# A change to a kernel

A Trainium2 kernel in raw Bass. Each change is traced through the code before it is run; then its result is given, and at the end why.

## The inputs

From the reference program:

~~~python
D_MODEL = 1024
BATCH = 1
SEQ = 256
DEPTH = 2
CHUNK = 64
Q_BLOCK = 128
PLE_DIM = 256
MLA_HEADS = 4
MLA_NOPE = 64
MLA_ROPE = 32
MLA_V = 64
MLA_Q_RANK = 192
MLA_KV_RANK = 128
ROPE_THETA = 10000.0
DIFF_HEADS = 4
DIFF_QK = 64
DIFF_V = 2 * DIFF_QK
SB_HEADS = 4
SB_D = 64
REL_BUCKETS = 32
REL_MAX_DIST = 128
N_EXPERTS = 16
N_GROUPS = 4
EXPERTS_PER_GROUP = N_EXPERTS // N_GROUPS
TOP_K = 2
D_EXPERT = 512
MLA_IN = MLA_Q_RANK + MLA_KV_RANK + MLA_ROPE
DIFF_IN = 2 * DIFF_HEADS * 2 * DIFF_QK + DIFF_HEADS * DIFF_V
SB_IN = 3 * SB_HEADS * SB_D
D_IN = MLA_IN + DIFF_IN + SB_IN
D_MIX = MLA_HEADS * MLA_V + DIFF_HEADS * DIFF_V + SB_HEADS * SB_D
DEEPNORM_ALPHA = (2 * DEPTH) ** 0.25
DEEPNORM_BETA = (8 * DEPTH) ** -0.25
EPS = 1e-5
NEG_INF = -1e30
N_META = 16
GRID_W = 64
BLOCK = 128
FRONT_PAD = BLOCK - N_META
EPS_2 = 1e-6
D_FF = 4 * D_MODEL
A_HEADS = 4
A_DK = 128
A_DV = 128
A_CHUNK = 64
A_CONV = 5
A_QKW = A_HEADS * A_DK
A_VW = A_HEADS * A_DV
B_HEADS = 8
B_KV = 2
def setup_inputs(seed=0):
    out = dict(first_inputs(seed))
    for name, value in second_inputs(seed + 1).items():
        if name != "x":
            out[name + "_2"] = value
    return out
def setup_inputs(seed=0):
    import zlib
    import numpy as np
    out = dict(_drawn_inputs(seed))
    spreads = {}
    factors = {'mla_q_norm': 8.0,
     'mla_kv_norm': 4.355,
     'attn_norm_g_2': 3.746,
     'a_out_norm_g_2': 6.909,
     'b_q_norm_g_2': 8.0,
     'b_k_norm_g_2': 8.0,
     'b_sink_2': 8.0,
     'c_q_norm_g_2': 8.0,
     'c_k_norm_g_2': 8.0}
    for name, (base, spread) in spreads.items():
        noise = np.random.default_rng([zlib.crc32(name.encode()), seed]).standard_normal(out[name].shape)
        drawn = base * np.exp(spread * noise) if base else spread * noise
        out[name] = __import__('jax').numpy.asarray(drawn.astype(out[name].dtype))
    for name, factor in factors.items():
        out[name] = (out[name] * factor).astype(out[name].dtype)
    return out
~~~

## The kernel

This version passes the check below. Parts that the changes do not touch are left out, as marked.

~~~python
import concourse.bass as bass
from concourse import mybir
from contextlib import ExitStack
import numpy as np
import math
F32 = mybir.dt.float32
F32R = mybir.dt.float32r
I32 = mybir.dt.int32
ALU = mybir.AluOpType
ACT = mybir.ActivationFunctionType
AX = mybir.AxisListType
P = 128
DM = 1024
KC = DM // P
S = 256
# ... lines 16 to 127 left out
def program(nc, A, out):
    ctx = ExitStack()
    with ctx:
# ... lines 131 to 137 left out
        ps = ctx.enter_context(nc.psum_tensor("ps", [P, 8, 512], F32))
# ... lines 139 to 397 left out
        kk_mm, row_in, row_mm, dec_arg, dec_exp, u_init, t_mm, t_ev = (sem(n) for n in (
            "kk_mm", "row_in", "row_mm", "dec_arg", "dec_exp", "u_init", "t_mm", "t_ev"))
# ... lines 400 to 419 left out
        dve_chain = sem("dve_chain")
# ... lines 421 to 432 left out
        s_mm, s_ready, s_exp = sem("s_mm"), sem("s_ready"), sem("s_exp")
# ... lines 434 to 643 left out
                    ff_load(L, 0, 1, 0)
                else:
                    sp.wait_ge(f2_mm, 8 * 8)
                    ff_load(L, 0, 1, 0)
                    ff_load(L, 1, 0, 1)
                    ff_load(L, 1, 1, 1)
                    sp.wait_ge(c_mm, NT2)
                    ff_load(L, 0, 0, 0)
                    for half in range(2):
                        sp.wait_ge(c_mm, NCG - 1 + half)
                        sp.dma_start(slot(4 + half, KC), cols_of("w_out_c", half * 512, 512)).then_inc(slot_full[4 + half], 16)
                with sp.Fori(1, FF_TURNS) as i:
                    for d in range(2):
                        sp.wait_ge(f1_mm, i * 8 + (32 * L + 4 * d - 4))
                        ff_load(L, i * 2 + d, 0, d)
                        sp.wait_ge(f2_mm, i * 16 + (64 * L + 8 * d - 8))
                        ff_load(L, i * 2 + d, 1, d)
                if L == 0:
                    sp.wait_ge(f1_mm, 4 * 7)
                    sp.dma_start(slot(0, KC), cols_of("w_qkv_c", C_QW, 2 * C_KVW)).then_inc(slot_full[0], 16)
            for half in range(2):
                for t in range(NT):
                    if t == 0:
                        sp.wait_ge(res_ev, KC * DEPTH + half + 1)
                    else:
                        sp.wait_ge(out_ready, half + 1)
                    c = slice(half * 512, half * 512 + 512)
                    sp.dma_start(out[t * P:(t + 1) * P, c], h[:, t, c]).then_inc(out_done, 16)
            sp.wait_ge(out_done, 16 * 2 * NT)
        @block.gpsimd
        def _(pool):
            pool.memset(eps2, EPS2)
            pool.memset(eps1, EPS)
            pool.memset(ones[:, :], 1.0).then_inc(setup_done, 1)
        @block.tensor
        def _(pe):
            def mm(o, lhsT, rhs, a, z):
                return pe.matmul(o, lhsT, rhs, start=a, stop=z)
            def turn_tile(src, t):
                for g in (2 * t, 2 * t + 1):
                    c0 = 4 * (g % 2)
                    for j in range(4):
                        ins = pe.transpose(ps[:, g, j * P:(j + 1) * P], src[:, t, (c0 + j) * P:(c0 + j + 1) * P], ident)
                    ins.then_inc(hT_mm, 1)
            def to_feature_major(src, n):
                for t in range(NT):
                    turn_tile(src, t)
                pe.wait_ge(hT_ev, 4 * (n + 1))
            def stay_busy(bank, count):
                for _ in range(count):
                    mm(ps[:, bank, :], ident, consts[:, 0:512], True, True)
            def normed_tile(n, t):
                pe.wait_ge(xhat_ready, NT * n + t + 1)
                turn_tile(h, t)
            def normed_chunk_in(n, t, c):
                pe.wait_ge((xT_act, xT_dve)[c // 4], KC * n + 4 * t + c % 4 + 1)
            pe.wait_ge(const_load, 16)
            pe.wait_ge(setup_done, 1)
            pe.wait_ge(h_load, 16)
            for l in range(DEPTH):
                if l > 0:
                    normed_tile(2 * l - 1, 0)
                else:
                    to_feature_major(h, 0)
                def project(first, end):
                    for i in range(first, end):
                        s, j, t, n = U_GROUPS[i]
                        if l > 0 and i == 1:
                            normed_tile(2 * l - 1, 1)
                        if i == 0 or U_GROUPS[i - 1][0] != s:
                            pe.wait_ge(slot_full[s], full(l, s))
                        if i >= 2:
                            pe.wait_ge(u_ev, NU * l + i - 1)
                        b = 6 + i % 2
                        w = ring[:, s * SLOT_W:s * SLOT_W + KC * W_COLS[s][1]].rearrange("p (k n) -> p k n", k=KC)
                        for k in range(KC):
                            if l > 0 and i < NT:
                                normed_chunk_in(2 * l - 1, i, k)
                            if j is None:
                                ins = mm(ps[:, b, 0:n], hT[:, k, t * P:(t + 1) * P], w[:, k, 0:n], k == 0, k == KC - 1)
                            else:
                                ins = mm(ps[:, b, 0:S], w[:, k, j * P:(j + 1) * P], hT[:, k, :], k == 0, k == KC - 1)
                        ins.then_inc(u_mm, 1)
                def turn_latents():
                    pe.wait_ge(mla_norm, l + 1)
                    for t in range(NT):
                        pe.transpose(ps[:, 0, t * P:(t + 1) * P], cqn[:, t, 0:P], ident)
                        pe.transpose(ps[0:MLA_QR - P, 0, S + t * P:S + (t + 1) * P], cqn[:, t, P:MLA_QR], ident)
                        ins = pe.transpose(ps[:, 1, t * P:(t + 1) * P], ckn[:, t, :], ident)
                    ins.then_inc(cT_mm, 1)
                def expand_latents():
                    pe.wait_ge(cT_ev, 3 * (l + 1))
                    pe.wait_ge(mla_load, 48 * (l + 1))
                    o = KC * MLA_IN
                    for t in range(NT):
                        mm(ps[:, t, 0:384], cqT[:, 0, t * P:(t + 1) * P], ring[:, o:o + 384], True, False)
                        mm(ps[:, t, 0:384], cqT[0:MLA_QR - P, 1, t * P:(t + 1) * P], ring[0:MLA_QR - P, o + 384:o + 768], False, True).then_inc(mq_mm, 1)
                    for t in range(NT):
                        mm(ps[:, 2 + t, :], ckT[:, t * P:(t + 1) * P], ring[:, o + 768:o + 1280], True, True).then_inc(mq_mm, 1)
                def turn_heads():
                    pe.wait_ge(mla_q, l + 1)
                    for t in range(NT):
                        for hd in range(MLA_H):
                            ins = pe.transpose(ps[0:MLA_QK, 4 + t, hd * P:(hd + 1) * P], qr[:, t, hd, :], ident)
                        ins.then_inc(qkT_mm, 1)
                    pe.wait_ge(mla_kv, l + 1)
                    for t in range(NT):
                        for hd in range(MLA_H):
                            ins = pe.transpose(ps[0:MLA_QK, 2 + t, hd * P:(hd + 1) * P], kr[:, t, hd, :], ident)
                        ins.then_inc(qkT_mm, 1)
                def latent_scores():
                    pe.wait_ge(qkT_ev, 4 * (l + 1))
                    for t in range(NT):
                        w = P * (t + 1)
                        for hd in range(MLA_H):
                            b, c = (0, hd * P) if t == 0 else (1 + hd // 2, (hd % 2) * S)
                            ins = mm(ps[:, b, c:c + w], qT[0:MLA_QK, hd, t * P:(t + 1) * P], kT[0:MLA_QK, hd, 0:w], True, True)
                        ins.then_inc(s_mm, 1)
                def turn_probs(t, src, banks):
                    for b in range(t + 1):
                        for hd in range(4):
                            ins = pe.transpose(ps[:, banks[b], hd * P:(hd + 1) * P], src[:, hd, b * P:(b + 1) * P], ident)
# ... lines 766 to 796 left out
                                r = slice(64 * (hd % 2), 64 * (hd % 2) + 64)
                                q, k = qk[r, 8 + pair, :], qk[r, 10 + pair, :]
                                ins = mm(ps[:, hd, part * S:S + part * P], k[:, part * P:part * P + P], q[:, part * P:], True, True)
                    ins.then_inc(z_mm, 1)
                def stick_sums():
                    pe.wait_ge(z_sp, l + 1)
                    for hd in range(SB_H):
                        mm(ps[:, hd, 0:384], C("tri_ge"), zt[:, hd, :], True, False)
                        ins = mm(ps[:, hd, P:S], ones[:, :], zt[:, hd, S:384], False, True)
                    ins.then_inc(z_sum, 1)
                def stick_weigh():
                    pe.wait_ge(u_ev, NU * (l + 1))
                    pe.wait_ge(z_exp, l + 1)
                    for t in range(NT):
                        for hd in range(SB_H):
                            c = slice(hd * SB_D, (hd + 1) * SB_D)
                            o = ps[:, SB_O_BANK[l][t], c]
                            ins = mm(o, zm[:, hd, t * P:(t + 1) * P], sv[:, 0, c], True, t == 0)
                            if t == 1:
                                ins = mm(o, zm[:, hd, S:384], sv[:, 1, c], False, True)
                        ins.then_inc(sbo_mm, 1)
                project(0, 5)
                turn_latents()
                project(5, 6)
                expand_latents()
                project(6, 8)
                turn_heads()
                project(8, 9)
                latent_scores()
                project(9, 11)
                latent_turn()
                if l > 0:
                    pe.wait_ge(u_ev, NU * l + U_LAST[2])
                    pe.wait_ge(s_ready, 4 * l + 2)
                    diff_scores(0)
                project(11, 12)
                if l > 0:
                    pe.wait_ge(s_ready, 4 * l + 3)
                    pe.wait_ge(pT_ev, 4 * l + 2)
                    diff_scores(1)
                latent_weigh()
                project(12, 15)
                pe.wait_ge(o_ev, 4 * l + 2)
                if l > 0:
                    pe.wait_ge(s_ready, 4 * l + 4)
                pe.wait_ge(u_ev, NU * l + U_LAST[4])
                stick_scores()
                project(15, 16)
                if l > 0:
                    diff_turn(0)
                    stick_sums()
                    pe.wait_ge(pT_ev, 4 * l + 3)
                    diff_turn(1)
                    project(16, 17)
                    pe.wait_ge(pT_ev, 4 * l + 4)
                    diff_weigh(0)
                    diff_weigh(1)
                    project(17, 18)
                    stick_weigh()
                else:
                    stick_sums()
                    project(16, 17)
                    diff_scores(0)
                    project(17, 18)
                    pe.wait_ge(z_arg, l + 1)
                    diff_scores(1)
                    stick_weigh()
                    for t in range(NT):
                        diff_turn(t)
                        pe.wait_ge(pT_ev, 4 * l + 3 + t)
                        diff_weigh(t)
                pe.wait_ge(sbo_ev, 2 * (l + 1))
                pe.wait_ge(prm_used, l + 1)
                for t in range(NT):
                    turn_tile(y, t)
                for t in range(NT):
                    pe.wait_ge(hT_ev, 4 * (l + 1) + 2 * t + 2)
                    pe.wait_ge(yT_ev, 4 * l + 2 * t + 2)
                    for half in range(2):
                        if t == 1 and half == 1:
                            normed_tile(2 * l, 0)
                        for q in range(4):
                            u = 4 * half + q
                            if t == 0:
                                pe.wait_ge(lo_ready, LAYER_UNITS * l + u + 1)
                            hi, lo = wo_hi(u), wo_unit(ring_r, u)
                            for e in range(2):
                                o, k, c = ps[:, 4 + 2 * half + t, :], 2 * q + e, slice(t * P, (t + 1) * P)
                                mm(o, yT_lo[:, k, c], hi[:, e, :], k == 0, False)
                                ins = mm(o, yT_hi[:, k, c], hi[:, e, :], False, False)
                                if t == 1 and e == 1:
                                    ins.then_inc(unit_used, 1)
                                ins = mm(o, yT_hi[:, k, c], lo[:, e, :], False, k == KC - 1)
                        ins.then_inc(mix_mm, 1)
                stay_busy(2, 3)
                normed_tile(2 * l, 1)
                stay_busy(7, 2)
                pe.wait_ge(p_load, 16 * 3 * (l + 1))
                for k in range(KC):
                    normed_chunk_in(2 * l, 1, k)
                    ins = mm(ps[0:NE, 4, 0:S], rw[:, k, :], hT[:, k, :], k == 0, k == KC - 1)
                ins.then_inc(rt_mm, 1)
                for c in range(2):
                    for t in range(NT):
                        ins = pe.transpose(ps[:, 5, c * S + t * P:c * S + (t + 1) * P], p_tok[:, t, c * P:(c + 1) * P], ident)
                ins.then_inc(ppT_mm, 1)
                def turn_scores():
                    pe.wait_ge(rt_ev, l + 1)
                    for t in range(NT):
                        ins = pe.transpose(ps[:, 6, t * NE:(t + 1) * NE], scores_T[:, t * P:(t + 1) * P], ident[0:NE, 0:NE])
                    ins.then_inc(rt_mm, 1)
                def rank():
                    pe.wait_ge(picked_ready, l + 1)
                    pk = picked.rearrange("p (t e) -> p t e", t=NT)
                    mm(ps[:, 7, 0:NE], C("tri_le"), pk[:, 0, :], True, True)
                    for o, own in ((NE, C("tri_le")), (2 * NE, ones[:, :])):
                        mm(ps[:, 7, o:o + NE], ones[:, :], pk[:, 0, :], True, False)
                        ins = mm(ps[:, 7, o:o + NE], own, pk[:, 1, :], False, True)
                    ins.then_inc(rank_mm, 1)
                for half in range(2):
                    if half == 0:
                        pe.wait_ge(hi_ready, LAYER_UNITS * l + HT_UNITS + 2)
                    for q in range(4):
                        u = 4 * half + q
                        pe.wait_ge(lo_ready, LAYER_UNITS * l + PLE_UNIT[u] + 1)
                        for t in range(NT):
                            for e in range(2):
                                k = 2 * q + e
                                mm(ps[:, 2 * half + t, :], hT_hi[:, k, cols(t)], ple_hi(u)[:, e, :], k == 0, False)
                                mm(ps[:, 2 * half + t, :], hT_hi[:, k, cols(t)], ple_unit(ring_r, u)[:, e, :], False, False)
                        if u == 1:
# ... lines 928 to 1002 left out
                        pe.wait_ge(sel_ready, i + R * (PAIRS + 1) + 2)
                        slot_gates(i * 2 + 2)
                        gather(0)
                    pe.wait_ge(tr_ev, i + R * PAIRS + 1)
                    if more:
                        gather(4)
                    pe.wait_ge(ht_ev, i + R * PAIRS + 1)
                    weights_in(i, 2)
                    for half in (1, 0):
                        if more:
                            pe.wait_ge((xg1_ev, xg0_ev)[half], i + R * (PAIRS + 1) + 2)
                        both(4 + half, hidT, lambda n: slot(n, FC)[:, :, half * 512:half * 512 + 512], 2, FC).then_inc(dn_mm, 1)
                def end(R, more):
                    pe.wait_ge(got0_ev, R * (PAIRS + 1) + (PAIRS + 1))
                    pe.wait_ge(got1_ev, R * (PAIRS + 1) + (PAIRS + 1))
                    if more:
                        scatter().then_inc(round_done, 1)
                        pe.wait_ge(gt_ev, R * (PAIRS + 1) + (PAIRS + 1))
                    else:
                        for t in range(NT):
                            for half in range(2):
                                mm(ps[:, 2 * t + half, :], pickT_r[:, t, :], got_hi[:, half * 512:half * 512 + 512], False, False)
                                mm(ps[:, 2 * t + half, :], pickT_r[:, t, :], got_lo[:, half * 512:half * 512 + 512], False, True).then_inc(sum_done, 1)
                        pe.wait_ge(gt_ev, R * (PAIRS + 1) + PAIRS)
                def close():
                    for g in range(4):
                        mm(ps[:, g, :], zeros[:, 0:P], zeros[:, 0:512], False, True).then_inc(sum_done, 1)
                rounds(pe, l, begin, turn, end, ((xg_mm, 2 * PAIRS + 2, 2), (gt_mm, PAIRS + 1, 1), (tr_mm, PAIRS, 0), (gu_mm, NE, 0),
                                                 (ht_mm, PAIRS, 0), (dn_mm, NE, 0), (round_done, 1, 1)), close)
            def mean_square(n, c):
                pe.wait_ge(sq_ready, SQ_BASE[n] + c + 1)
                ins = mm(ps[:, MS_BANK[n], 0:FN[n]], ones[:, :], sqF[:, c, 0:FN[n]], c == 0, c == KC - 1)
                if c == KC - 1:
                    ins.then_inc(ms_mm, 1)
            def project_out(L):
                n = FF_N[L]
                for u in range(8):
                    q = OUT_Q[L][u % 4]
                    if u < 4:
                        pe.wait_ge(uT_ev, OUT_X[L][u])
                    pe.wait_ge(lo_ready, OUT_UNITS[L] + u + 1)
                    hi, lo = OUT_HI[L][u], out_unit(ring_r, L, u)
                    for j in range(4):
                        c = 4 * (u // 4) + j
                        if c == 7 and u == 4:
                            pe.wait_ge(res_ev, KC * L + 1)
                        o, w = ps[:, OUT_BANK[c], 0:n], slice(j * P, (j + 1) * P)
                        for e in range(2):
                            k = 2 * q + e
                            mm(o, hi[:, e, w], Y_HI[L][k][:, 0:n], u % 4 == 0 and e == 0, False)
                            ins = mm(o, hi[:, e, w], uT_lo[:, k, 0:n], False, False)
                            if j == 3 and e == 1:
                                ins.then_inc(unit_used, 1)
                            ins = mm(o, lo[:, e, w], Y_HI[L][k][:, 0:n], False, u % 4 == 3 and e == 1)
                        if u % 4 == 3:
                            ins.then_inc(wo_mm, 1)
                    if u >= 4:
                        mean_square(2 * L + 1, u - 4)
                for c in range(4, KC):
                    mean_square(2 * L + 1, c)
                if L == 0:
                    stay_busy(5, 3)
                else:
                    residual_in()
            def residual_in():
                for g in OUT_ORDER:
                    half, tk = g % 2, g // 2
                    pe.wait_ge(res_ev, KC * DEPTH)
                    if 4 + g == MS_BANK[3]:
                        pe.wait_ge(rs_ready, 2 * DEPTH)
                    for c in range(4):
                        mm(ps[:, 4 + g, c * P:(c + 1) * P], R[:, 4 * half + c, cols(tk)], ident, c == 0, False)
            def attend(which, q, k, v, probs, pTs, kvw, tile_rows, later_queries=None, gates=None, before_turn=None):
                steps, base = ATT[which], ATT_BASE[which]
                def score(i):
                    t, g = steps[i]
                    if which == 0:
                        r, (a, b, c) = tile_rows(t), SCORE_BANK
                        if i > 0:
                            pe.wait_ge(s_taken, GRP * (i - 1) + 3)
                        mm(ps[0:r, a, 0:LT], q(t, g, 0), k(g), True, True)
                        if i == 0:
                            pe.wait_ge(dec_arg, 2 * NT2 - 1)
                        mm(ps[0:r, b, 0:LT], q(t, g, 1), k(g), True, True)
                        mm(ps[0:r, a, LT:LT + SPLIT], q(t, g, 3), k(g)[:, 0:SPLIT], True, True)
                        mm(ps[0:r, b, LT:LT + SPLIT], q(t, g, 3), k(g)[:, SPLIT:LT], True, True).then_inc(s_mm, 1)
                        if i > 0:
                            pe.wait_ge(s_taken, GRP * i)
                        mm(ps[0:r, c, 0:LT], q(t, g, 2), k(g), True, True).then_inc(s_mm, 1)
                        return
                    for hd in range(GRP):
                        if i > 0:
                            pe.wait_ge(s_taken, GRP * (base - ATT_BASE[0] + i - 1) + hd + 1)
                        ins = mm(ps[0:tile_rows(t), hd, 0:LT], q(t, g, hd), k(g), True, True)
                    ins.then_inc(s_mm, 1)
                def turn(i):
                    t, _ = steps[i]
                    r = tile_rows(t)
                    if i > 0:
                        pe.wait_ge(pT_ev, base + i)
                    pe.wait_ge(p_ready, P_BASE[which] + i + 1)
                    for b in range(NT2):
                        for hd in range(GRP):
                            ins = pe.transpose(ps[0:rows(b), 4 + b, hd * P:hd * P + r], probs[i % 3][0:r, hd, cols(b)], ident[0:r, 0:r])
                    ins.then_inc(pT_mm, 1)
                def weigh(i):
                    t, g = steps[i]
                    r = tile_rows(t)
                    pe.wait_ge(pT_ev, base + i + 1)
                    if i > 0:
                        pe.wait_ge(o_ev, base + i)
                    for b in range(NT2):
                        if kvw == P:
                            ins = mm(ps[:, 7, :], v(b, g), pTs[i % 2][0:rows(b), b, :, :], b == 0, b == NT2 - 1)
                            continue
                        for odd in range(2):
                            o = ps[kvw * odd:kvw * odd + kvw, 7, 0:2 * r].rearrange("p (c s) -> p c s", c=2)
                            ins = mm(o, v(b, g), pTs[i % 2][0:rows(b), b, odd::2, 0:r], b == 0, b == NT2 - 1)
                    ins.then_inc(o_mm, 1)
                score(0)
                if later_queries:
                    later_queries()
                if gates:
                    gates(0)
                for i in range(len(steps) + 2):
                    if i + 1 < len(steps):
                        if later_queries and i == 1:
                            pe.wait_ge(qT2_ev, 4 + 6)
                        score(i + 1)
                    if before_turn:
                        before_turn(i - len(steps) + 1)
                    if gates and i in (3, 4, 5):
                        gates(i - 2)
                    if 0 < i <= len(steps):
                        turn(i - 1)
                    if i > 1:
                        weigh(i - 2)
            def head_sums(c):
                pe.wait_ge(sq_ready, SQ_BASE[0] + KC + c + 1)
                if 0 < c < 4:
                    pe.wait_ge(l2_log, c)
                mm(ps[:, max(c, 3), 0:LT], ones[:, :], cacc[:, c, :], True, True).then_inc(l2_mm, 1)
            def meta_quarters(b, w, n):
                for q in range(KC // 4):
                    for j in range(4):
                        k = 4 * q + j
                        ins = mm(ps[32 * j:32 * j + 32, b, 0:n], h_t[:, k * LT + S:k * LT + S + 32], w[:, k, 0:n], q == 0, q == KC // 4 - 1)
                ins.then_inc(part_mm, 1)
            def meta_sum(m, b, n):
                pe.wait_ge(part_ev, m + 1)
                return mm(ps[0:N_META, b, 0:n], C("fold"), META_PART[m][:, 0:n], True, True)
            def decay_sums():
                pe.wait_ge(decay_dve, 2)
                for t in range(NT2):
                    for d in range(2):
                        mm(ps[:, 3, t * 8 + d * 4:t * 8 + d * 4 + 4], C("tri_le" if d == 0 else "tri_ge"), g3[:, t, d * 4:d * 4 + 4], True, True)
                mm(ps[:, 3, 24:48], ones[:, :], g_t, True, True).then_inc(gc_mm, 1)
            def decay_rows(n):
                def row(bank, of, rhs):
                    for hd in range(A_H):
                        ins = mm(ps[:, bank, hd * P:(hd + 1) * P], of[:, hd:hd + 1].to_broadcast([P, P]), rhs, True, True)
                    return ins
                def gates(t, d):
                    return g3[:, t, d * 4:d * 4 + 4], C("tri_le" if d == 0 else "tri_ge")
                (t0, d0), (t1, d1) = DEC_PAIRS[n]
                if n > 0:
                    pe.wait_ge(dec_exp, 2 * n)
                row(0, *gates(t0, d0)).then_inc(row_mm, 1)
                if n > 0:
                    pe.wait_ge(dec_arg, 2 * n)
                row(1, beta3[:, t0, d0 * 4:d0 * 4 + 4], ident)
                row(2, beta3[:, t1, d1 * 4:d1 * 4 + 4], ident).then_inc(row_in, 1)
                pe.wait_ge(dec_exp, 2 * n + 1)
                row(0, *gates(t1, d1)).then_inc(row_mm, 1)
            for c in range(KC):
                pe.transpose(ps[:, 4, c * N_META:(c + 1) * N_META], h[0:N_META, NT, c * P:(c + 1) * P], ident[0:N_META, 0:N_META])
            stay_busy(7, 5)
            for t in range(NT):
                normed_tile(2 * DEPTH - 1, t)
            for c in range(KC):
                mean_square(0, c)
            for i, (s, j, t, n) in enumerate(AB_GROUPS[:NAB_FIRST]):
                if i == 0 or AB_GROUPS[i - 1][0] != s:
                    pe.wait_ge(slot_full[s], ab_full[s])
                b = 4 + i % 4
                w = ring[:, s * SLOT_W:s * SLOT_W + KC * (KVB if s == 5 else 512)].rearrange("p (k n) -> p k n", k=KC)
                if i + 1 in AB_META:
                    pe.wait_ge(ab_ev, i - 2)
                    meta_quarters(4 + (i + 1) % 4, w, n)
                elif i >= 4:
                    pe.wait_ge(ab_ev, i - 3)
                if i in AB_META:
                    pe.wait_ge(const2_load, 80)
                    ins = meta_sum(AB_META.index(i), b, n)
                for k in range(0 if i in AB_META else KC):
                    if i == 0:
                        pe.wait_ge(uT_full, k + 1)
                    if j is None:
                        ins = mm(ps[0:rows(t), b, 0:n], uT[:, k, cols(t)], w[:, k, 0:n], k == 0, k == KC - 1)
                    else:
                        ins = mm(ps[:, b, 0:LT], w[:, k, j * P:(j + 1) * P], uT[:, k, :], k == 0, k == KC - 1)
                ins.then_inc(ab_mm, 1)
                if i == NA + 4:
                    decay_sums()
                    decay_rows(0)
                if i == NA + 5:
                    decay_rows(1)
                if i >= NA + 6:
                    head_sums(i - NA - 6)
            pe.wait_ge(ab_ev, NAB_FIRST)
            for c in range(NAB_FIRST - NA - 6, 2 * A_H):
                head_sums(c)
            decay_rows(2)
            pe.wait_ge(qn_ready, 1)
            pe.wait_ge(l2_log, 2 * A_H)
            for t in range(NT2):
                for hp in range(4):
                    ins = pe.transpose(ps[:, 4 + t, hp * P:hp * P + rows(t)], qp[0:rows(t), t, hp * P:(hp + 1) * P], ident[0:rows(t), 0:rows(t)])
                ins = pe.transpose(ps[:, 7, cols(t)], tkvb[0:rows(t), t, BA:BA + B_KVW], ident[0:rows(t), 0:rows(t)])
                ins.then_inc(qT2_mm, 1)
            pe.wait_ge(qT2_ev, 4)
            pe.wait_ge(dec_exp, 2 * NT2)
            def gate_half(n):
                i, j = NAB_FIRST + n // 2, A_H - 2 + n // 2
                if n == 0:
                    pe.wait_ge(dec_arg, 2 * NT2)
                elif n == 2:
                    pe.wait_ge(ab_ev, i)
                w = ring[:, 4 * SLOT_W:5 * SLOT_W].rearrange("p (k n) -> p k n", k=KC)
                for k in range(KC // 2 * (n % 2), KC // 2 * (n % 2) + KC // 2):
                    ins = mm(ps[:, Z_BANK, 0:LT], w[:, k, j * P:(j + 1) * P], uT[:, k, :], k == 0, k == KC - 1)
                if n % 2:
                    ins.then_inc(ab_mm, 1)
            def key_products(bank, t, q):
                tc = slice(t * P, (t + 1) * P)
                for hd in range(A_H):
                    ins = mm(ps[:, bank, hd * P:(hd + 1) * P], qkvF[:, A_H + hd, tc], qkvF[:, A_H * (1 - q) + hd, tc], True, True)
                ins.then_inc(kk_mm, 1)
            def first_keys(i):
                if i == 0:
                    pe.wait_ge(l2_done, 2 * A_H)
                    pe.wait_ge(s_ready, ATT_BASE[1])
                    key_products(0, 0, 0)
                elif i == 1:
                    key_products(1, 1, 0)
            attend(0, lambda t, g, hd: qpT[64 * g:64 * g + 64, hd, cols(t)], lambda g: kpT[64 * g:64 * g + 64, :],
                   lambda b, g: tkvb[0:rows(b), b, BA + B_KVW + g * B_HD:BA + B_KVW + (g + 1) * B_HD], w_prob, w_pT, B_HD, rows, gates=gate_half,
                   before_turn=first_keys)
            def turn_factors(units):
                for t, d, u in units:
                    pe.wait_ge(u_init, u + 1)
                    for hd in range(A_H):
                        for r in BLOCKS:
                            ins = mm(ps[r, 4 + u, hd * HB:(hd + 1) * HB], UC[u][r, hd, :], ident[r, r], True, True)
                    ins.then_inc(t_mm, 1)
            def each_meta(fn):
                for d in range(2):
                    for hd in range(A_H):
                        ins = fn(d, hd, (d * A_H + hd) * NM)
                return ins
            def meta_products():
                tc = slice(NT * P, NT * P + NM)
                pe.wait_ge(u_init, COUPLED)
                for q, at in ((0, PSM_KK), (1, PSM_KQ)):
                    for hd in range(A_H):
                        ins = mm(ps[0:NM, 0, at + hd * NM:at + (hd + 1) * NM], qkvF[:, A_H + hd, tc], qkvF[:, A_H * (1 - q) + hd, tc], True, True)
                ins.then_inc(kk_mm, 1)
            def turn_meta():
                pe.wait_ge(u_init, META_INIT)
                each_meta(lambda d, hd, c: mm(ps[0:NM, 0, PSM_X + c:PSM_X + c + NM], UCM[:, d, hd, :], ident[0:NM, 0:NM], True, True)).then_inc(t_mm, 1)
            def meta_couplings(lev):
                pe.wait_ge(bt_ready, {3: 9, 4: 18, 5: 23}[lev])
                pe.wait_ge(t_ev, META_TURNED)
                if lev > 3:
                    pe.wait_ge(ut_ready, before_level(lev))
                each_meta(lambda d, hd, c: mm(ps[0:NM, 0, PSM_X + c:PSM_X + c + NM], BTM[:, d, hd, :], TM[:, d, hd, :], True, True)).then_inc(x_mm, 1)
            def meta_updates(lev):
                pe.wait_ge(x_ev, before_level(lev) + 5)
                ins = each_meta(lambda d, hd, c: mm(ps[0:NM, 0, PSM_V + c:PSM_V + c + NM], XCM[:, d, hd, :], UCM[:, d, hd, :], True, True))
                if META_AT[lev] < 3:
                    ins = each_meta(lambda d, hd, c: mm(ps[0:NM, 0, PSM_X + c:PSM_X + c + NM], UCM[:, d, hd, :], XCM[:, d, hd, :], True, True))
# ... lines 1284 to 1322 left out
                    xb = 4 + u
                    pe.wait_ge(x_ev, before_level(lev) + i + 1)
                    for hd in range(A_H):
                        c = slice(256 + hd * HB, 256 + (hd + 1) * HB)
                        if lev < LEVELS - 1:
                            for r in BLOCKS:
                                ins = mm(ps[r, xb, c], XC[u][r, hd, :], UC[u][r, hd, :], True, True)
                        else:
                            near, far = BLOCKS[d], BLOCKS[1 - d]
                            ins = mm(ps[near, xb, c], XC[u][far, hd, :], U_[t][d][far, hd, far], True, True)
                    if lev < LEVELS - 1:
                        for hd in range(A_H):
                            for r in BLOCKS:
                                ins = mm(ps[r, xb, hd * HB:(hd + 1) * HB], UC[u][r, hd, :], XC[u][r, hd, :], True, True)
                    ins.then_inc(vw_mm, 1)
                if lev == 1:
                    key_products(3, 1, 1)
                    meta_products()
                if lev in META_AT:
                    meta_updates(lev)
                    tokens_of(2 * lev - 5)
            pe.wait_ge(pT_ev, ATT_BASE[1])
            pe.wait_ge(o_ev, ATT_BASE[1])
            for lev in range(1, LEVELS):
                inverse_level(lev)
            pe.wait_ge(ut_ready, INV_ALL)
            pe.wait_ge(t_ev, ZEROED)
            def with_state(i):
                s, d, t = SCAN[i]
                tc = slice(t * P, (t + 1) * P)
                pe.wait_ge(st_ready, i - 1)
                for hd in range(A_H):
                    mm(ps[:, d, hd * P:(hd + 1) * P], qkvF[:, A_H + hd, tc], state[d][:, hd, :], True, True)
                for hd in range(A_H):
                    ins = mm(ps[:, 2 + d, hd * P:(hd + 1) * P], qkvF[:, hd, tc], state[d][:, hd, :], True, True)
                ins.then_inc(ks_mm, 1)
            def new_values(i):
                s, d, t = SCAN[i]
                pe.wait_ge(r_ready, i + 1)
                for hd in range(A_H):
                    ins = mm(ps[:, 4 + d, hd * P:(hd + 1) * P], U_[t][d][:, hd, :], resid[d][:, hd, :], True, True)
                ins.then_inc(vn_mm, 1)
            def from_values(i):
                s, d, t = SCAN[i]
                pe.wait_ge(vn_ev, i + 1)
                if s < 2:
                    pe.wait_ge(kdec_ready, i + 1)
                    for hd in range(A_H):
                        mm(ps[:, d, hd * P:(hd + 1) * P], kdec[d][:, hd, :], vnew[d][:, hd, :], True, True)
                for hd in range(A_H):
                    ins = mm(ps[:, 6 + d, hd * P:(hd + 1) * P], QKT[t][d][:, hd, :], vnew[d][:, hd, :], True, True)
                ins.then_inc(os_mm, 1)
            for i in range(0, len(SCAN), 2):
                for d in range(2):
                    if i > 0:
                        with_state(i + d)
                for d in range(2):
                    new_values(i + d)
                for d in range(2):
                    from_values(i + d)
            stay_busy(5, 7)
            pe.wait_ge(gated_step, 2)
            for t in range(NT2):
                for c in range(A_H):
                    ins = pe.transpose(ps[:, 2 * t, c * rows(t):(c + 1) * rows(t)], oacc[0:rows(t), t, c * P:(c + 1) * P], ident[0:rows(t), 0:rows(t)])
                ins.then_inc(yT_mm, 1)
            project_out(0)
            def feed_forward(L):
                def hidden(U, n, d, q, j):
                    pe.wait_ge(lo_ready, U + 1)
                    hi, lo = ff_hi[n % HI_BUFS], ff_unit(ring_r, d, q)
                    for e in range(2):
                        k = 2 * q + e
                        for f in range(4):
                            o, c = ps[:, f, 0:FF_N[L]], slice(f * P, (f + 1) * P)
                            mm(o, hi[:, e, c], uT_hi[:, k, 0:FF_N[L]], k == 0, False)
                            ins = mm(o, hi[:, e, c], uT_lo[:, k, 0:FF_N[L]], False, False)
                            if e == 1 and f == 3:
                                ins.then_inc(unit_used, 1)
                            ins = mm(o, lo[:, e, c], uT_hi[:, k, 0:FF_N[L]], False, k == KC - 1)
                            if k == KC - 1:
                                ins.then_inc(f1_mm, 1)
                def products(U, n, d, q):
                    pe.wait_ge(lo_ready, U + 1)
                    hi, lo = ff_hi[n % HI_BUFS], ff_unit(ring_r, d, q)
                    for e in range(2):
                        f = 2 * (q % 2) + e
                        for b in range(4):
                            o, c = ps[:, 4 + b, 0:FF_N[L]], slice(b * P, (b + 1) * P)
                            mm(o, hi[:, e, c], fh_hi[d][:, f, 0:FF_N[L]], f == 0, False)
                            ins = mm(o, hi[:, e, c], fh_lo[d][:, f, 0:FF_N[L]], False, False)
                            if e == 1 and b == 3:
                                ins.then_inc(unit_used, 1)
                            ins = mm(o, lo[:, e, c], fh_hi[d][:, f, 0:FF_N[L]], False, f == 3)
                            if f == 3:
                                ins.then_inc(f2_mm, 1)
                for q in range(4):
                    pe.wait_ge(uT_ev, (4 + KC) * L + 4 + 2 * (q + 1))
                    hidden(FF_UNITS[L] + q, q, 0, q, 0)
                def products_by_token(U, n, d, q, stop):
                    pe.wait_ge(lo_ready, U + 1)
                    hi, lo, half = ff_hi[n % HI_BUFS], ff_unit(ring_r, d, q), (q - 4) // 2
                    for tk in range(NT):
                        o = ps[:, 4 + 2 * tk + half, :]
                        for e in range(2):
                            f = 2 * (q % 2) + e
                            mm(o, fh_hi[d][:, f, cols(tk)], hi[:, e, :], False, False)
                            ins = mm(o, fh_lo[d][:, f, cols(tk)], hi[:, e, :], False, False)
                            if tk == NT - 1 and e == 1:
                                ins.then_inc(unit_used, 1)
                            ins = mm(o, fh_hi[d][:, f, cols(tk)], lo[:, e, :], False, stop and f == 3)
                        if q % 2:
                            ins.then_inc(f2_mm, 2)
                def step(j, d, first=False, last=False):
                    for U, n, dd, q, ahead in ff_units(L, j, d, last):
                        if ahead:
                            if q == 0:
                                pe.wait_ge(f1_relu, j * 4 + (32 * L + 4 + 4))
                            hidden(U, n, dd, q, j)
                        else:
                            if q == 4:
# ... lines 1444 to 1492 left out
        def _(act):
# ... lines 1494 to 1535 left out
            for l in range(DEPTH):
# ... lines 1537 to 1595 left out
                def latent_exps(t):
                    act.wait_ge(s_ready, 4 * l + t + 1)
# ... lines 1598 to 1602 left out
                def diff_exps(t):
                    act.wait_ge(s_ready, 4 * l + 3 + t)
# ... lines 1605 to 1781 left out
            def attend(which, probs, pTs, tile_rows, between=None):
                steps, base = ATT[which], ATT_BASE[which]
                def exps(i):
                    t, g = steps[i]
                    r = tile_rows(t)
                    act.wait_ge(s_ready, base + i + 1)
# ... lines 1788 to 2029 left out
        def _(dve):
# ... lines 2031 to 2090 left out
            for l in range(DEPTH):
# ... lines 2092 to 2141 left out
                for t in range(NT):
# ... lines 2143 to 2149 left out
                    ts(nm[:, 4 * t:4 * t + 4], m, -MLA_QK ** -0.5, None, ALU.mult).then_inc(s_ready, 1)
# ... lines 2151 to 2166 left out
                def diff_masked(t):
# ... lines 2168 to 2176 left out
                    ts(nm[:, 8 * t:8 * t + 8], mx[:, 8 * t:8 * t + 8], -1.0, None, ALU.mult).then_inc(s_ready, 1)
# ... lines 2178 to 2431 left out
            def attend(which, probs, tile_rows, between=None):
                steps, base = ATT[which], ATT_BASE[which]
                def masked(i):
# ... lines 2435 to 2462 left out
                    ts(nm2[0:r, c], mx2[0:r, c], -1.0, None, ALU.mult).then_inc(s_ready, 1)
# ... lines 2464 to 2888 left out
~~~

## The check

Each version is built for the chip and then run in the instruction-level simulator with its race detector on. The run must end, and the outputs must be finite and agree with the reference within bounds. A version can fail by a data race, a semaphore race, a deadlock, NaN or inf, wrong values, a read of memory that it has not written, or a refusal by the build. The simulator fills memory that was never written with NaN and refuses most reads of bytes that still belong to an earlier tile.

## Change 1, to the kernel above

~~~diff
--- before.py
+++ after.py
@@ -1220,6 +1220,7 @@
                     ins = pe.transpose(ps[:, 4 + t, hp * P:hp * P + rows(t)], qp[0:rows(t), t, hp * P:(hp + 1) * P], ident[0:rows(t), 0:rows(t)])
                 ins = pe.transpose(ps[:, 7, cols(t)], tkvb[0:rows(t), t, BA:BA + B_KVW], ident[0:rows(t), 0:rows(t)])
                 ins.then_inc(qT2_mm, 1)
+            stay_busy(2, 2)
             pe.wait_ge(qT2_ev, 4)
             pe.wait_ge(dec_exp, 2 * NT2)
             def gate_half(n):
~~~

### Trace

1. The diff has one hunk. It adds `stay_busy(2, 2)` after the `for t in range(NT2)` transpose loop and before `pe.wait_ge(qT2_ev, 4)`. It issues two matmuls on TensorE into `ps[:, 2, :]`, PSUM bank 2, all 128 partitions and 512 fp32 columns. The operands are `ident` and `consts[:, 0:512]`. It touches no semaphore.

2. Are the operands legal and written? `mm(ps[:, bank, :], ident, consts[:, 0:512], True, True)` reads SBUF and fills one 2 KiB bank. The stream began with `pe.wait_ge(const_load, 16)`, and `stay_busy(7, 5)` made the same reads earlier in this stream. The shape is 128 x 512, the limit of one bank. This closes.

3. Can it hang or upset a count? The helper contains no wait and no `then_inc`. `qT2_mm` is attached to each tile's last transpose, which stays before the new matmuls, so no semaphore value changes. This closes.

4. What occupies bank 2 at that point? The last earlier writer is in `decay_rows(2)`: `row(2, beta3[:, t1, d1 * 4:d1 * 4 + 4], ident).then_inc(row_in, 1)`. It writes four 128-column blocks, the entire bank. So bank 2 holds the beta rows of the third pair, and `row_in` announces them to a consumer on another engine. `head_sums` uses `max(c, 3)`, hence banks 3 to 7, and the transposes use `4 + t` and 7, so none of these replaces bank 2.

5. What releases bank 2? Running `decay_rows` by hand: n=0 has no opening wait. For n=1, `pe.wait_ge(dec_arg, 2 * n)` demands 2 before rows 1 and 2 are overwritten. For n=2 it demands 4. Two `dec_arg` increments therefore cover the two beta banks of each pair, and the third pair is finished at 6, given NT2 = 3 tiles and two directions (`for t in range(NT2): for d in range(2)`). `dec_exp` guards bank 0: 2n before its first write, 2n+1 before its second.

6. Does the printed code demand that final release elsewhere? `score(0)` has `pe.wait_ge(dec_arg, 2 * NT2 - 1)`, that is 5, before its second bank. `gate_half(0)` has `pe.wait_ge(dec_arg, 2 * NT2)`, that is 6, before `Z_BANK`. Both come after the new line. The definitions of `Z_BANK` and `SCORE_BANK` are left out, but the release pattern of step 5 does not depend on them.

7. Which waits lie between the beta write and the new matmuls? Inside `decay_rows(2)` there is `pe.wait_ge(dec_exp, 2 * n + 1)`, which is 5 and concerns bank 0's first row. Then come `pe.wait_ge(qn_ready, 1)` and `pe.wait_ge(l2_log, 2 * A_H)`. The first releases `qp` for the transposes; the second concerns the head sums. Could either imply `dec_arg` 6 through the consumer's own order? The VectorE and ScalarE lines are left out, so that cannot be excluded from print. However, the later waits for 5 and 6 would then be idle, which points the other way. `dec_exp` 6 is also waited for only after the new line.

8. Does TensorE order help? The PSUM page of the Trainium skill states that matmul writes land in issue order. That orders the new writes after the beta row only; it says nothing about the reader. On the printed waits, the consumer's read of bank 2 is unordered with a TensorE overwrite of the same bank and all four quadrants. The same page says that such an overlap raises `PSUM_COLLISION`, and that colliding reads mostly return wrong data.

9. If the overwrite wins, the reader takes `consts` values for beta, which would spoil a decay matrix. That consequence is second to the missing order.

10. Does anything later need bank 2's old contents, or accumulate onto the filler? `gate_half` starts its group with `k == 0`, and `stay_busy` closes each matmul with start and stop both True. This place adds nothing.

11. Weighing: operands, counts and later groups hold. The fault met first is the write to bank 2 without `dec_arg` at 6, while the third pair's beta rows are still to be read. The residual chance of a pass is an unseen consumer order that makes `qn_ready` or `l2_log` imply that release. The forecast is a data race on PSUM bank 2.

Verdict before the run: it fails with a data race (chance of passing: 9 in 100).

### Result

The version failed with a data race.

~~~text
PsumBankConflict: PSUM bank conflict (core 0): DVE READ(ps) and the earlier PE WRITE(ps) both use PSUM bank 2, partitions 0-31, and nothing orders them: the earlier instruction is PE instruction #2671 and engine DVE is only synchronized with PE instructions through #2654.
Prior Instruction I-3243 :  PE Matmult out=[dt.float32@ps_set+1024:[[4096, 128], [1, 512]]] in=[dt.float32@consts_set:[[1486, 128], [1, 512]], dt.float32@consts_set:[[1486, 128], [1, 128]]] start_tensor_calc=True stop_tensor_calc=True tile_size=(128, 128) tile_position=(0, 0) 
Current Instruction I-10275 : DVE TensorTensor wait:S[dve_chain]>=345 out=[dt.float32@ring_set+4608:[[24576, 128], [1, 512]]] in=[dt.float32@ring_set+1536:[[24576, 128], [1, 512]], dt.float32@ps_set+1024:[[4096, 128], [1, 512]]] op=AluOpType.mult  update:S[dec_arg]++1
~~~

## Trying a fix

Steps 5 to 8 found this: PE #2671, the filler Matmult, wrote bank 2, while DVE I-10275, counted by `dec_arg`, was ordered only through PE #2654. The filler needs an already released bank. Bank 3 qualifies after `pe.wait_ge(l2_log, 2 * A_H)`.

~~~diff
--- before.py
+++ after.py
@@ -1221,5 +1221,5 @@
                 ins = pe.transpose(ps[:, 7, cols(t)], tkvb[0:rows(t), t, BA:BA + B_KVW], ident[0:rows(t), 0:rows(t)])
                 ins.then_inc(qT2_mm, 1)
-            stay_busy(2, 2)
+            stay_busy(3, 2)
             pe.wait_ge(qT2_ev, 4)
             pe.wait_ge(dec_exp, 2 * NT2)
~~~

The `head_sums` calls for c from 0 to 3 are the last printed writes to bank 3, and `l2_log` at 2 * A_H follows their reads. The transposes use banks 4 to 7, so bank 3 stays idle until the scores. No count or wait changes, and no deadlock is added. The small remaining risk is a left-out reader of bank 3 that `l2_log` does not cover. Chance of passing: 91 in 100.

The patched version passed the check.

The run confirms that filler into bank 3 is accepted where bank 2 was refused; the patched version was not run on a chip. The patch cures the fault, adds no wait and keeps both matmuls in place. "the last printed writes to bank 3" is false beyond the filler: `key_products(3, 1, 1)` writes it later. That `l2_log` follows the reads of bank 3 and that the bank idles until the scores both rest on left-out lines; the pass bears out only that the filler's use of bank 3 is ordered.

## Why change 1 failed

The rule is the message's "nothing orders them": a TensorE write to a PSUM bank and quadrant must be ordered after the other engine's last read there, here by a wait that covers it. Before the change, no printed TensorE write to bank 2 stood between `decay_rows(2)` and the `dec_arg` waits. On a chip, by the PSUM page, overlapping accesses raise `PSUM_COLLISION` and mostly spoil the read; an earlier overwrite hands DVE `consts` instead of beta.

The trace in hindsight. Steps 4 to 7 decided it. Step 7 left open whether unseen consumer order made `qn_ready` or `l2_log` imply the release of bank 2; the message settles that they do not. It also names VectorE as the reader, which step 4 could only call another engine, and places the PE write first, the case that step 9 treated. The patched version shows that filler at this position is not itself the fault: the fault was the use of bank 2 there, before any wait that covers its reader. `Z_BANK` and `SCORE_BANK` stay unprinted; the finding did not need them.

To carry over. When a filler matmul is added, find the last writer of its PSUM bank and the wait that shows the bank's reader has finished, and check that this wait precedes the filler on TensorE.
